# A change to a kernel

A Trainium2 kernel in raw Bass. Each change is traced through the code before it is run; then its result is given, and at the end why.

## The inputs

From the reference program:

~~~python
D_MODEL = 1024
BATCH = 1
SEQ = 512
DEPTH = 2
CHUNK = 64
Q_BLOCK = 128
MIX_WIDTH = D_MODEL
FOX_HEADS = 8
FOX_HEAD_DIM = 64
FOX_WIDTH = FOX_HEADS * FOX_HEAD_DIM
RET_HEADS = 4
RET_HEAD_DIM = 128
RET_WIDTH = RET_HEADS * RET_HEAD_DIM
IN_WIDTH = 3 * FOX_WIDTH + FOX_HEADS + 4 * RET_WIDTH
ROPE_BASE = 10000.0
N_GROUPS = 4
EXPERTS_PER_GROUP = 8
N_EXPERTS = N_GROUPS * EXPERTS_PER_GROUP
TOP_K_INNER = 2
D_EXPERT = D_MODEL // 2
DISPATCH_BLOCK = 128
RMS_EPS = 1e-6
kernel_name = 'hybrid_fox_retnet_hmoe_trunk'
_drawn_inputs = setup_inputs
def setup_inputs(seed: int = 0) -> dict:
    key = jax.random.key(seed)
    ks = jax.random.split(key, 14)
    f32 = jnp.float32
    def nrm(k, shape, scale):
        return jax.random.normal(k, shape, f32) * scale
    return {
        'x': nrm(ks[0], (BATCH, SEQ, D_MODEL), 1.0),
        'norm_mix_w': 1.0 + nrm(ks[1], (DEPTH, D_MODEL), 0.1),
        'w_in': nrm(ks[2], (DEPTH, D_MODEL, IN_WIDTH), D_MODEL ** -0.5),
        'fox_forget_b': jax.random.uniform(ks[3], (DEPTH, FOX_HEADS), f32, 1.0, 3.0),
        'w_out': nrm(ks[4], (DEPTH, MIX_WIDTH, D_MODEL), MIX_WIDTH ** -0.5),
        'norm_ffn_w': 1.0 + nrm(ks[5], (DEPTH, D_MODEL), 0.1),
        'w_router_group': nrm(ks[6], (DEPTH, D_MODEL, N_GROUPS), D_MODEL ** -0.5),
        'b_router_group': nrm(ks[7], (DEPTH, N_GROUPS), 0.01),
        'w_router_expert': nrm(ks[8], (DEPTH, D_MODEL, N_EXPERTS), D_MODEL ** -0.5),
        'b_router_expert': nrm(ks[9], (DEPTH, N_EXPERTS), 0.01),
        'w_expert_gate': nrm(ks[10], (DEPTH, N_EXPERTS, D_MODEL, D_EXPERT), D_MODEL ** -0.5),
        'w_expert_up': nrm(ks[11], (DEPTH, N_EXPERTS, D_MODEL, D_EXPERT), D_MODEL ** -0.5),
        'w_expert_down': nrm(ks[12], (DEPTH, N_EXPERTS, D_EXPERT, D_MODEL), D_EXPERT ** -0.5),
        'norm_final_w': 1.0 + nrm(ks[13], (D_MODEL,), 0.1),
    }
def setup_inputs(seed=0):
    import zlib
    import numpy as np
    out = dict(_drawn_inputs(seed))
    spreads = {}
    factors = {'b_router_group': 3.272}
    for name, (base, spread) in spreads.items():
        noise = np.random.default_rng([zlib.crc32(name.encode()), seed]).standard_normal(out[name].shape)
        drawn = base * np.exp(spread * noise) if base else spread * noise
        out[name] = __import__('jax').numpy.asarray(drawn.astype(out[name].dtype))
    for name, factor in factors.items():
        out[name] = (out[name] * factor).astype(out[name].dtype)
    return out
~~~

## The kernel

This version passes the check below. Parts that the changes do not touch are left out, as marked.

~~~python
import numpy as np
import concourse.bass as bass
from concourse import mybir
from contextlib import ExitStack
F32 = mybir.dt.float32
F32R = mybir.dt.float32r
I16 = mybir.dt.int16
I32 = mybir.dt.int32
ALU = mybir.AluOpType
ACT = mybir.ActivationFunctionType
AX = mybir.AxisListType
P = 128
DEPTH, T, D = 2, 512, 1024
NT = T // P
KC = D // P
FH, FD = 8, 64
RH, RD = 4, 128
CHUNK = 64
NG, EPG, TOPK = 4, 8, 2
NE = NG * EPG
DE = D // 2
EPS = 1e-6
ROPE_BASE = 10000.0
NEG = -3.0e38
SLOTS = 64
N_SMALL = 6 * DEPTH + 2 * (DEPTH - 1)
MAXBLK = T // SLOTS
NOV = max(k for k in range(NE * MAXBLK)
          if min(k, NE) * (SLOTS + 1) + max(k - NE, 0) * SLOTS <= T * TOPK)
NMORE = NOV + NOV % 2
NCOL = NE + NMORE
EMPTY = 2 * T
assert T & (T - 1) == 0
EXPERT = 2 * KC * DE + (DE // P) * D
RING = 3
TAIL = NE % RING or RING
SLAB = KC * P
# ... lines 38 to 45 left out
RAW, CUT = 2, 3
WR0 = 2 * EXPERT
WS0 = WR0 + RAW * SLAB
FP = FH // 2
# ... lines 50 to 54 left out
PLEN = P * NT * (NT + 1) // 2
# ... lines 56 to 60 left out
AREA = CS0 + 2 * T
# ... lines 62 to 75 left out
def pblk(qb):
    return P * qb * (qb + 1) // 2
def tblk(j):
    return sum(T - P * i for i in range(j))
def const_layout():
    parts = [("ident", P), ("mask", P), ("ones", P), ("lower", P), ("slot", P),
             ("g", NG), ("o", EPG), ("over", MAXBLK - 1), ("step", MAXBLK - 1), ("blk", NMORE),
             ("row", TOPK * NT), ("off", 1), ("eps", 1), ("one", 1), ("head", FH)]
    at, out = 0, {}
    for name, n in parts:
        out[name] = (at, at + n)
        at += n
    return out, at
CONST, NCONST = const_layout()
# ... lines 90 to 92 left out
    def put(name, v):
        c[:, CONST[name][0]:CONST[name][1]] = v
# ... lines 95 to 123 left out
KINDS = ("fq", "fk", "fv", "rq", "rk", "rv", "rg")
FF_COL = 3 * FH * FD
UNITS = ([("ff",)] + [(kind, i) for kind in ("fv", "rv") for i in range(4)]
         + [(kind, i) for i in range(4) for kind in ("fq", "fk")]
         + [(kind, i) for kind in ("rq", "rk", "rg") for i in range(4)])
COLUMN = {("ff",): FF_COL}
COLUMN.update({(kind, i): 512 * n + (0 if kind in ("fv", "rv") else P * i) + (FH if n >= 3 else 0)
               for n, kind in enumerate(KINDS) for i in range(4)})
NU = len(UNITS)
def steps():
    out = [("normT", c) for c in range(KC)]
    first = 1 + 8 + 4
    out += UNITS[:first]
    for n, unit in enumerate(UNITS[first:]):
        m, j = n // NT, n % NT
        out += [("S", m, j), unit]
        if m:
            out += [("PT", 2 * m - 2, j), ("PT", 2 * m - 1, j)]
            if j:
                out += [("PV", m - 1, j - 1)]
            elif m > 1:
                out += [("PV", m - 2, NT - 1)]
    last = [("PT", FH - 2), ("PT", FH - 1)]
    out += [("RS", 0, 0), ("RS", 0, 1)] + [(*h, 0) for h in last] + [("PV", FP - 2, 3), ("RS", 0, 2)]
    out += [(*h, 1) for h in last] + [("PV", FP - 1, 0)]
    out += [(*h, 2) for h in last] + [("RS", 0, 3), ("PV", FP - 1, 1)]
    out += [(*h, 3) for h in last] + [("ws", 0), ("ws", 1), ("RS", 1, 0), ("PV", FP - 1, 2), ("RS", 1, 1), ("PV", FP - 1, 3)]
    out += [("RS", 1, 2), ("RS", 1, 3)]
    out += [("RV", 0), ("mh", 0), ("mh", 1), ("ws", 2)] + [("RS", 2, j) for j in range(NT)] + [("ml", 0), ("ml", 1)]
    out += [("RV", 1), ("RN", 0), ("mh", 2), ("mh", 3), ("ws", 3), ("ws", 4)]
    out += [("RS", 3, j) for j in range(NT)] + [("ml", 2), ("ml", 3)]
    out += [("RV", 2), ("RN", 1), ("mh", 4), ("ws", 5), ("ml", 4)]
    out += [("RV", 3), ("RN", 2), ("mh", 5), ("ws", 6), ("ws", 7), ("ml", 5), ("begin", 0, 0), ("RN", 3)]
    out += [("begin", 0, 1), ("mh", 6), ("ml", 6), ("begin", 1, 0), ("begin", 1, 1), ("mh", 7), ("ml", 7)]
    for i in range(4):
        for stage in range(3):
            at = out.index(("gate", i, stage - 1) if stage else ("rg", i)) + 2
            while out[at][0] not in ("S", "PT", "RS") or out[at][2] % 2:
                at += 1
            out.insert(at, ("gate", i, stage))
    out += [("wo", 0, 0), ("wo", 0, 1), ("wo", 1, 0), ("wo", 1, 1), ("fT", 0, 0), ("fT", 0, 1),
            ("wo", 2, 0), ("wo", 2, 1), ("lg", 0, 0), ("lg", 0, 1), ("fT", 1, 0), ("fT", 1, 1), ("wo", 3, 0),
            ("fT", 2, 0), ("fT", 2, 1), ("lg", 1, 0), ("lg", 1, 1), ("fT", 3, 0), ("lg", 2, 0), ("lg", 2, 1),
            ("lg", 3, 0), ("wo", 3, 1), ("fT", 3, 1), ("lg", 3, 1), ("rank",), ("table",), ("wtab",)]
    return out
STEPS = steps()
def banks():
    acc, uses, where = 0, [0] * 8, {}
    for s in STEPS + [("more",)]:
        kind = s[0]
        if kind in ("gate", "mh", "ml", "ws"):
            continue
        if kind == "begin":
            s = ("wo", *s[1:])
        if kind in ("S", "fv", "rv"):
# ... lines 179 to 188 left out
        if kind == "PT":
            b = 4 + s[1] % 2
        elif kind == "PV":
            s = ("O", s[1])
            b = 6 + s[1] % 2
        elif kind == "normT":
            b = s[1]
        elif kind == "RS":
            b = 2 + (s[2] if s[1] else s[2] % 2)
        elif kind == "RV":
            b = 6 + s[1] % 2
        elif kind == "RN":
            b = 4 + s[1] % 2
        elif kind == "lg":
# ... lines 203 to 215 left out
        elif s not in where:
# ... lines 217 to 222 left out
WHERE, USES = banks()
def trunk_kernel(nc, x, norm_mix_w, w_in, fox_forget_b, w_out, norm_ffn_w, w_router_group, b_router_group,
                 w_router_expert, b_router_expert, w_expert_gate, w_expert_up, w_expert_down, norm_final_w,
                 const, rope, decay, number, out):
    with ExitStack() as ctx:
        def sb(name, shape, dt=F32):
            return ctx.enter_context(nc.sbuf_tensor(name, shape, dt))
        def sem(name):
            return ctx.enter_context(nc.semaphore(name))
        rows_dram = nc.dram_tensor("rows", [2 * T, 512], F32, kind="Internal").ap()
# ... lines 233 to 253 left out
        def k(name):
            return kst[:, CONST[name][0]:CONST[name][1]]
        def at(start, n, parts=P):
            return area[0:parts, start:start + n]
        def split(name, start, shape):
            return nc.alloc_sbuf_tensor_at(name, [P, *shape], F32R, offset=area_base + 4 * start)
# ... lines 260 to 270 left out
        rg = at(RG0, RH * T).rearrange("p (h t) -> p h t", h=RH)
# ... lines 272 to 280 left out
        probT = [at(PT0, PLEN), at(MX0 + FP * T, PLEN)]
# ... lines 282 to 297 left out
        def rt(*shape):
            n = int(np.prod(shape))
            v = at(free[0], n)
            free[0] += n
            if len(shape) == 1:
                return v
            names = "abcd"[:len(shape)]
            return v.rearrange(f"p ({' '.join(names)}) -> p {' '.join(names)}",
                               **{c: s for c, s in zip(names, shape)})
        def rt_one_pass(name, *shape):
            start = -(-free[0] // 8) * 8
            free[0] = start + int(np.prod(shape))
            return split(name, start, list(shape))
# ... lines 311 to 339 left out
        bank = [ctx.enter_context(nc.psum_tensor(f"bank{i}", [P, 512], F32)) for i in range(8)]
        full = [sem(f"bank{i}_full") for i in range(8)]
        freed = [sem(f"bank{i}_free") for i in range(8)]
        s_const, s_small = sem("const_loaded"), sem("small_loaded")
        s_first = sem("first_layer_small_loaded")
# ... lines 345 to 350 left out
        s_mh, s_ml = sem("mixed_hi_ready"), sem("mixed_lo_ready")
        s_decay, s_rope = sem("decay_loaded"), sem("rope_loaded")
        s_fz = sem("forget_gate_abs_ready")
        s_fl = sem("forget_gate_ln_ready")
        s_ffc = sem("forget_sums_ready")
        s_fz0 = sem("forget_rows_cleared")
        s_fhi, s_flo = sem("forget_sums_hi_ready"), sem("forget_sums_lo_ready")
        s_vm = sem("value_slab_done")
        s_rstd = sem("rstd_ready")
        s_xn = sem("xn_ready")
        s_max = sem("row_max_ready")
        s_exp = sem("exp_done")
        s_prob = sem("prob_ready")
        s_swap = sem("rope_swapped")
        s_rot = sem("rope_done")
        s_gabs = sem("gate_abs_ready")
        s_gln = sem("gate_ln_ready")
        s_glog = sem("gate_log_sigmoid_ready")
        s_gexp = sem("gate_sigmoid_ready")
        s_gate = sem("gate_done")
        s_sd = sem("decayed_scores_ready")
        s_ro = sem("retention_out_ready")
        s_sq = sem("retention_square_ready")
        s_rln = sem("retention_rstd_ready")
        s_ret = sem("retention_done")
        s_xmid = sem("x_after_mixer")
        s_rstd2 = sem("ffn_rstd_ready")
        s_xn2 = sem("ffn_xn_ready")
        s_rows = [sem(f"rows{i}_saved") for i in range(2)]
        s_rtw = sem("router_weights_scaled")
        s_sums = sem("sums_rounded")
        s_rin = sem("router_exp_asked")
        s_rexp = sem("router_exp_done")
        s_hot = sem("choices_ready")
        s_tabin = sem("one_hots_of_experts_ready")
        s_hots = sem("one_hots_of_slots_ready")
        s_tab = sem("tables_ready")
        s_wtin, s_wt = sem("slot_weight_one_hots_ready"), sem("slot_weights_ready")
        s_xgz = sem("gathered_rows_cleared")
        s_morein = sem("more_one_hots_ready")
        s_more = sem("further_tables_ready")
        s_wb = sem("ffn_weight_spread")
        s_w = [[sem(f"slot{s}_{n}_loaded") for n in ("gate_up_a", "gate_up_b", "down")] for s in range(RING)]
        s_gi = sem("gathers_issued")
        s_gat = [sem(f"rows_gathered{i}") for i in range(3)]
        s_xtf, s_xt = sem("block_transposed"), sem("block_input_ready")
        s_gh = sem("gate_up_half_done")
# ... lines 398 to 414 left out
        def result(name, layer):
            b, n = WHERE[name]
            return b, layer * USES[b] + n + 1
        def is_full(eng, name, layer):
            b, n = result(name, layer)
            eng.wait_ge(full[b], n)
        def is_taken(eng, name, layer):
            b, n = result(name, layer)
            eng.wait_ge(freed[b], 2 * n)
        def may_fill(eng, name, layer):
            b, n = result(name, layer)
            if not isinstance(n, int) or n > 1:
                eng.wait_ge(freed[b], 2 * (n - 1))
        def spread_use(layer, e, t):
            return 2 * (layer * NE + e) + t // 2 + 1
        block = ctx.enter_context(nc.Block())
        @block.sync
        def _(sp):
# ... lines 433 to 451 left out
            def load_norms(l):
                if l:
                    sp.dma_start(nmw[:, l, :], norm_mix_w[l].rearrange("(c p) -> p c", p=P),
                                 allow_slow_non_contiguous=True).then_inc(s_small, 16)
                    sp.dma_start(fgb[:, l:l + 1], fox_forget_b[l].rearrange("(h a) -> h a", a=1)
                                 ).then_inc(s_small, 16)
                sp.dma_start(nfw[:, l, :], norm_ffn_w[l].rearrange("(c p) -> p c", p=P),
                             allow_slow_non_contiguous=True).then_inc(s_small, 16)
                sp.dma_start(nfe[:, l, :].rearrange("p (h j) -> p h j", h=2),
                             norm_ffn_w[l].rearrange("(h p j) -> p h j", h=2, j=4)).then_inc(s_small, 16)
            def load_router(l):
                sp.dma_start(rtw[:, l, :, 0:NG], w_router_group[l].rearrange("(c p) n -> p c n", p=P)
                             ).then_inc(s_small, 16)
                sp.dma_start(rtw[:, l, :, NG:], w_router_expert[l].rearrange("(c p) n -> p c n", p=P)
                             ).then_inc(s_small, 16)
                sp.dma_start(rtb[:, l, 0:NG], b_router_group[l:l + 1, :].broadcast_to([P, NG])
                             ).then_inc(s_small, 16)
                sp.dma_start(rtb[:, l, NG:], b_router_expert[l:l + 1, :].broadcast_to([P, NE])
                             ).then_inc(s_small, 16)
            def down_rows(layer, e):
                return w_expert_down[layer, bass.ds(e, 1), :, :].rearrange("a (b p j) n -> p (a b) (j n)", b=2, p=P)
            def load_rows(layer, e, slot, half, i):
                c0, c1 = KC // 2 * half, KC // 2 * (half + 1)
                weight = (w_expert_gate, w_expert_up)[i]
                sp.dma_start(wexp[slot][0][:, i, c0:c1, :].rearrange("p c n -> p (c n)"),
                             weight[layer, bass.ds(e, 1), P * c0:P * c1, :]
                             .rearrange("a (p c) n -> p (a c n)", p=P)).then_inc(s_w[slot][half], 16)
            def load_gate_up(layer, e, slot):
                for half in range(2):
                    for i in range(2):
                        load_rows(layer, e, slot, half, i)
            def load_down(layer, e, slot):
                sp.dma_start(wexp[slot][1].rearrange("p (b j) n -> p b (j n)", b=2), down_rows(layer, e)
                             ).then_inc(s_w[slot][2], 16)
            for layer in range(DEPTH):
# ... lines 487 to 503 left out
                        load_norms(n // 2 - 6)
                def load_w_out(i):
                    sp.dma_start(wo[i], w_out[layer, :, 512 * i:512 * (i + 1)].rearrange("(c p) n -> p c n", p=P)
                                 ).then_inc(s_wo[i], 16)
                is_full(sp, UNITS[-1], layer)
                for half in range(2):
                    load_w_out(half)
                for half in range(2):
                    load_rows(layer, 0, 0, half, 1)
                sp.wait_ge(s_ret, RH * (layer + 1))
                load_gate_up(layer, 1, 1)
                load_down(layer, 1, 1)
                is_full(sp, ("wo", 3, 0), layer)
                for half in range(2):
                    load_rows(layer, 0, 0, half, 0)
                for half in range(2):
                    load_rows(layer, 2, 2, half, 0)
                is_full(sp, ("wo", 3, 1), layer)
                for i in range(2):
                    sp.wait_ge(s_rows[i], 16 * (NT // 2) * (layer + 1))
                load_down(layer, 0, 0)
                sp.wait_ge(s_gi, layer * NE + 2)
                for half in range(2):
                    load_rows(layer, 2, 2, half, 1)
                load_down(layer, 2, 2)
                def load_expert(e, slot):
                    for half, used in enumerate((s_gh, s_gu)):
                        sp.wait_ge(used, e + (layer * NE - RING + 1))
                        for i in range(2):
                            load_rows(layer, e, slot, half, i)
                    sp.wait_ge(s_yf, e + (layer * NE - RING + 1))
                    load_down(layer, e, slot)
                for e in range(RING, NE):
                    load_expert(e, e % RING)
                sp.wait_ge(s_yf, (layer + 1) * NE - 2)
                if layer + 1 < DEPTH:
                    for n in range(RAW):
                        load_slab(layer + 1, n)
                else:
                    sp.dma_start(at(FW0, D), norm_final_w.rearrange("(a n) -> a n", a=1).broadcast_to([P, D])
                                 ).then_inc(s_fw, 16)
                sp.wait_ge(s_more, layer + 1)
                n_more = sp.value_load(ovn[0:1, 0:1], min_val=0, max_val=NOV)
# ... lines 547 to 568 left out
        def _(pool):
            for layer in range(DEPTH):
# ... lines 571 to 584 left out
                for t in range(NT):
                    pool.wait_ge(s_xn2, layer * NT + t + 1)
                    dst = rows_dram.rearrange("(h r) n -> r h n", h=2)[t * P:(t + 1) * P, :, :]
                    pool.dma_start(dst, xn2[t % 2].rearrange("p (h n) -> p h n", h=2)).then_inc(s_rows[t % 2], 16)
                pool.wait_ge(s_ret, RH * (layer + 1))
                nc.gpsimd.memset(at(XG0, 3 * 512), 0.0).then_inc(s_xgz, 1)
                pool.wait_ge(s_xgz, layer + 1)
# ... lines 592 to 594 left out
                def gather(e):
                    pool.indirect_dma_start(out=xg[e % 3], out_offset=None, in_=rows_dram,
                                            in_offset=bass.IndirectOffsetOnAxis(ap=gath[:, e:e + 1], axis=0),
                                            bounds_check=2 * T - 1, oob_is_err=False).then_inc(s_gat[e % 3], 16)
                    pool.sem_inc(s_gi, 1)
                for e in range(RING):
# ... lines 601 to 629 left out
        def _(act):
            chain = [0]
            def link(ins):
                chain[0] += 1
                ins.then_inc(s_act, 1)
                act.wait_ge(s_act, chain[0])
            def rstd(src, t, junk, sig):
                link(nc.scalar.activation(junk, src, ACT.Square, accum_out=stat[:, t:t + 1]))
                link(nc.scalar.activation(stat[:, 8 + t:9 + t], stat[:, t:t + 1], ACT.Ln, bias=k("eps"),
                                          scale=1.0 / D))
                nc.scalar.activation(stat[:, 16 + t:17 + t], stat[:, 8 + t:9 + t], ACT.Exp, scale=-0.5
                                     ).then_inc(sig, 1)
# ... lines 642 to 646 left out
            for layer in range(DEPTH):
                def split_slab(n, layer=layer):
                    g = layer * NU + n
                    act.wait_ge(s_slab[g % RAW], 16 * (g // RAW + 1))
                    nc.scalar.activation(w_hi[g % CUT][:, :, :], slab[g % RAW], ACT.Copy).then_inc(s_whi, 1)
                for t in range(NT):
                    if layer == 0:
# ... lines 654 to 658 left out
                if layer == 0:
                    for n in range(RAW):
                        split_slab(n)
                    for i, name in enumerate(("lower", "ones")):
                        nc.scalar.activation(sums[:, i, :], k(name), ACT.Copy).then_inc(s_sums, 1)
                    nc.scalar.activation(head[:, :], k("head"), ACT.Copy).then_inc(s_sums, 1)
                    act.wait_ge(s_first, 32)
                else:
# ... lines 667 to 669 left out
                for s in STEPS:
# ... lines 671 to 684 left out
                    elif kind == "fq":
                        b, n = result(s, layer)
                        is_full(act, s, layer)
                        nc.scalar.activation(qT[:, s[1], :], bank[b][:, :], ACT.Copy, scale=FD ** -0.5
                                             ).then_inc(freed[b], 2)
                    elif kind in ("fv", "rv"):
                        if s == ("fv", 1):
                            act.wait_ge(s_ffc, layer + 1)
                            act.wait_ge(s_fz0, layer + 1)
                            for i in (0, 64):
                                nc.scalar.activation(forget[i:i + FH, :], negc, ACT.Copy).then_inc(s_fhi, 1)
                        if s[1] == 3:
                            dst = fv if kind == "fv" else rv
                            for t in range(NT):
                                b, n = result(("v", kind, t), layer)
                                is_full(act, ("v", kind, t), layer)
                                nc.scalar.activation(dst[:, t, :], bank[b][:, :], ACT.Copy).then_inc(freed[b], 2)
                    elif kind in ("rq", "rk"):
                        b, n = result(s, layer)
# ... lines 704 to 712 left out
                    elif kind == "rg":
                        b, n = result(s, layer)
                        is_full(act, s, layer)
                        nc.scalar.activation(rg[:, s[1], :], bank[b][:, :], ACT.Copy).then_inc(freed[b], 2)
                    elif kind == "gate" and s[2] == 0:
                        buf = tmp[s[1] % 2]
# ... lines 719 to 737 left out
                    elif kind == "PT":
                        h, j = s[1], s[2]
                        b, n = result(s, layer)
                        is_full(act, s, layer)
                        nc.scalar.activation(probT[h % 2][:, tblk(j):tblk(j) + T - P * j], bank[b][:, P * j:T], ACT.Copy
                                             ).then_inc(freed[b], 2)
                    elif kind == "PV" and s[2] == NT - 1:
                        m = s[1]
                        b, n = result(("O", m), layer)
                        is_full(act, ("O", m), layer)
                        nc.scalar.activation(mixed[:, m, :], bank[b][:, :], ACT.Copy).then_inc(freed[b], 2)
                    elif kind == "ws":
                        half, c = s[1] // 4, 2 * (s[1] % 4)
                        act.wait_ge(s_wo[half], 16 * (layer + 1))
                        nc.scalar.activation(wo_hi[half][:, c:c + 2, :], wo[half][:, c:c + 2, :], ACT.Copy
                                             ).then_inc(s_woh, 1)
                    elif kind == "mh":
                        m = s[1]
                        if m < FH // 2:
                            is_taken(act, ("O", m), layer)
                        else:
                            act.wait_ge(s_ret, RH * layer + m - FH // 2 + 1)
                        nc.scalar.activation(mix_hi[:, m, :], mixed[:, m, :], ACT.Copy).then_inc(s_mh, 1)
                    elif kind == "RV":
                        r = s[1]
                        b, n = result(s, layer)
                        is_full(act, s, layer)
                        if r < 2:
                            act.wait_ge(s_gate, RH * (layer + 1))
                        else:
                            act.wait_ge(s_ret, layer * RH + r - 1)
                        nc.scalar.activation(tmp[r % 2], bank[b][:, :], ACT.Square).then_inc(s_sq, 1)
                        nc.scalar.activation(probT[0][:, T * (r % 2):T * (r % 2 + 1)], bank[b][:, :], ACT.Copy
                                             ).then_inc(freed[b], 2)
                    elif kind == "RN":
                        r = s[1]
                        b, n = result(s, layer)
                        is_full(act, s, layer)
                        m = mixed[:, RH + r, :]
                        link(nc.scalar.activation(m, bank[b][:, :], ACT.Ln, bias=k("eps"), scale=1.0 / RD))
                        nc.scalar.activation(m, m, ACT.Exp, scale=-0.5).then_inc(s_rln, 1)
                    elif kind == "wo" and s[2] == 1:
                        t = s[1]
                        act.wait_ge(s_xmid, layer * NT + t + 1)
                        if t >= 2:
                            act.wait_ge(s_rows[t % 2], 16 * (layer * (NT // 2) + t // 2))
                        rstd(xres[:, t, :], t, xn2[t % 2], s_rstd2)
                    if s in UNITS and UNITS.index(s) + CUT < NU:
                        if kind in ("fv", "rv"):
                            if s[1] < 3:
                                act.wait_ge(s_vm, layer * 6 + (0 if kind == "fv" else 3) + s[1] + 1)
                        else:
                            is_full(act, s, layer)
                        split_slab(UNITS.index(s) + CUT)
                act.wait_ge(s_rin, 2 * layer + 1)
# ... lines 793 to 797 left out
                def expert(e):
# ... lines 799 to 808 left out
                    act.wait_ge(s_yf, g)
                    nc.scalar.activation(y_hi[e % 2][:, :], bank[3][:, :], ACT.Copy, scale=slot_w[:, e:e + 1]
                                         ).then_inc(s_yh, 1)
                for e in range(NE - 1):
# ... lines 813 to 816 left out
                with act.If(n_more > 0):
                    with act.Fori(0, NOV) as j:
                        with act.If(n_more > j):
                            act.wait_ge(o["gate_up"], j + 1)
                            nc.scalar.activation(sg, bank[1][:, 0:256], ACT.Silu).then_inc(o["silu"], 1)
                            act.wait_ge(o["down"], j + 1)
                            nc.scalar.activation(y_hi[1][:, :], bank[3][:, :], ACT.Copy,
                                                 scale=slot_w[:, bass.ds(j + NE, 1)]).then_inc(o["out_hi"], 1)
                expert(NE - 1)
# ... lines 826 to 830 left out
        def _(dve):
            chain = [0]
            def link(ins):
                chain[0] += 1
                ins.then_inc(s_dve, 1)
                dve.wait_ge(s_dve, chain[0])
            tt, ts, red = nc.vector.tensor_tensor, nc.vector.tensor_scalar, nc.vector.tensor_reduce
            def ffn_rows(layer, t):
                dve.wait_ge(s_rstd2, layer * NT + t + 1)
                ts(xn2[t % 2].rearrange("p (h j q) -> p h j q", h=2, j=4),
                   xres[:, t, :].rearrange("p (h q j) -> p h j q", h=2, j=4), stat[:, 16 + t:17 + t], None, ALU.mult
                   ).then_inc(s_xn2, 1)
            def over(v, n):
                return v.unsqueeze(1).broadcast_to([P, n, v.shape[1]])
            def each(v, n):
                return v.unsqueeze(len(v.shape)).broadcast_to([*v.shape, n])
            def first_of(scores, best, index, onehot, scratch, n):
                link(tt(scratch, scores, each(best, n), ALU.is_equal))
                link(tt(scratch, scratch, over(index, NT), ALU.mult))
                link(red(i1, scratch, AX.X, ALU.min))
                link(tt(onehot, over(index, NT), each(i1, n), ALU.is_equal))
            a12f = a12.rearrange("p k t g e -> p k t (g e)")
            def picked(i, v):
                link(tt(rsel, a12f, v, ALU.mult))
                link(red(pick[:, i, :, :], rsel, AX.X, ALU.add))
                return pick[:, i, :, :].rearrange("p k t -> p (k t)")
            def rows_of(layer, name, c0, c1):
                b, n = result(name, layer)
                is_full(dve, name, layer)
                ts(gath[:, c0:c1], bank[b][:, 0:c1 - c0], k("off"), None, ALU.add).then_inc(freed[b], 1)
                return ts(slot_tok[:, c0:c1], bank[b][:, 0:c1 - c0], float(EMPTY), None, ALU.add)
            def slot_weights(layer):
# ... lines 863 to 870 left out
                is_full(dve, ("wtab",), layer)
                nc.vector.tensor_copy(slot_w[:, 0:NE], bank[b][:, 0:NE]).then_inc(freed[b], 2)
                is_taken(dve, ("wtab",), layer)
                dve.sem_inc(s_wt, 1)
            def route(layer):
# ... lines 876 to 905 left out
                b, n = result(("table",), layer)
                rows_of(layer, ("table",), 0, NE).then_inc(freed[b], 1)
                is_taken(dve, ("table",), layer)
                dve.sem_inc(s_tab, 1)
            def normalise(layer, t):
                dve.wait_ge(s_rstd, layer * NT + t + 1)
                ts(xn_mix[:, t, :], xres[:, t, :], stat[:, 16 + t:17 + t], None, ALU.mult).then_inc(s_xn, 1)
            def final_rows(t):
                if t == 1:
                    dve.wait_ge(s_fw, 16)
                dve.wait_ge(s_rstd, DEPTH * NT + t + 1)
                nc.vector.scalar_tensor_tensor(out=at(FN0 + t * D, D), in0=xres[:, t, :], scalar=stat[:, 16 + t:17 + t],
                                               in1=at(FW0, D), op0=ALU.mult, op1=ALU.mult).then_inc(s_fin, 1)
            def further(layer):
                b, n = result(("rank",), layer)
                nc.vector.tensor_copy(cnt, bank[b][:, NT * NE:(NT + 1) * NE]).then_inc(freed[b], 2)
                is_taken(dve, ("rank",), layer)
                link(tt(cmp_ov, each(cnt, MAXBLK - 1), over(k("over"), NE), ALU.is_ge))
# ... lines 924 to 945 left out
            for layer in range(DEPTH):
# ... lines 947 to 952 left out
                for s in STEPS:
                    kind = s[0]
                    if kind == "normT":
# ... lines 956 to 958 left out
                        nc.vector.scalar_tensor_tensor(out=h_lo[:, c, :], in0=bank[b][:, :],
                                                       scalar=nmw[:, layer, c:c + 1], in1=h_hi[:, c, :].bitcast(F32),
                                                       op0=ALU.mult, op1=ALU.subtract).then_inc(freed[b], 2)
                    elif kind == "ff":
                        b, n = result(s, layer)
                        is_full(dve, s, layer)
                        z, az, ln = at(PB0, T, FH), at(PB0 + T, T, FH), at(PB0 + 2 * T, T, FH)
                        ts(z, bank[b][0:FH, :], fgb[:, layer:layer + 1], None, ALU.add).then_inc(freed[b], 2)
                        is_taken(dve, s, layer)
                        link(ts(at(PB0 + 3 * T, T, FH), z, -1.0, None, ALU.mult))
# ... lines 969 to 975 left out
                    elif kind == "fk":
                        b, n = result(s, layer)
                        is_full(dve, s, layer)
                        nc.vector.tensor_copy(kT[:, s[1], :], bank[b][:, :]).then_inc(freed[b], 2)
                    elif s == ("fv", 2):
                        dve.wait_ge(s_fhi, 2 * (layer + 1))
# ... lines 982 to 984 left out
                    elif kind in ("rq", "rk"):
# ... lines 986 to 990 left out
                        dve.wait_ge(s_swap, 2 * (rot + 1))
                        tt(dst, bank[b][:, :], cos, ALU.mult).then_inc(freed[b], 2)
                        link(tt(tmp[rot % 2], tmp[rot % 2], sin, ALU.mult))
                        is_taken(dve, s, layer)
                        tt(dst, dst, tmp[rot % 2], ALU.add).then_inc(s_rot, 1)
                        rot += 1
                    elif kind == "gate":
# ... lines 998 to 1005 left out
                        if s[2] == 0:
                            is_taken(dve, ("rg", i), layer)
                            if i >= 2:
                                dve.wait_ge(s_gate, layer * RH + i - 1)
                            stt(out=buf, in0=g, scalar=-1.0, in1=g, op0=ALU.mult, op1=ALU.min).then_inc(s_gabs, 1)
                        elif s[2] == 1:
# ... lines 1012 to 1014 left out
                        else:
                            dve.wait_ge(s_gexp, done)
                            tt(g, g, buf, ALU.mult).then_inc(s_gate, 1)
                    elif kind == "S":
                        m, qb = s[1], s[2]
                        heads = [(2 * m + i, srow + i + 1) for i in range(2)]
                        srow += 2
                        for h, row in heads:
                            b, n = result(("S", h, qb), layer)
                            is_full(dve, ("S", h, qb), layer)
                            diag = bank[b][:, P * qb:P * (qb + 1)]
                            link(tt(diag, diag, k("mask"), ALU.add))
                            red(rowsum[:, row % 2:row % 2 + 1], bank[b][:, 0:P * (qb + 1)], AX.X, ALU.max, negate=True
                                ).then_inc(s_max, 1)
                        for h, row in heads:
                            b, n = result(("S", h, qb), layer)
                            dve.wait_ge(s_exp, row)
                            dve.sem_inc(freed[b], 2)
                            share = rowsum[:, 4 + row % 2:5 + row % 2]
                            link(nc.vector.reciprocal(share, rowsum[:, 2 + row % 2:3 + row % 2]))
                            pr = prob[h % 4][:, pblk(qb):pblk(qb) + P * (qb + 1)]
                            ts(pr, pr, share, None, ALU.mult).then_inc(s_prob, 1)
                    elif kind == "RS":
                        r, j = s[1], s[2]
                        b, n = result(s, layer)
                        if r == 0 and j == 0:
                            dve.wait_ge(s_decay, 16 * (layer + 1))
                        is_full(dve, s, layer)
                        tt(prob[r % 2][:, tblk(j):tblk(j) + T - P * j], bank[b][:, P * j:T], dk[:, r, 0:T - P * j],
                           ALU.mult).then_inc(freed[b], 2)
                    elif kind == "ml":
                        m = s[1]
                        dve.wait_ge(s_mh, layer * KC + m + 1)
                        tt(mix_lo[:, m, :], mixed[:, m, :], mix_hi[:, m, :].bitcast(F32), ALU.subtract
                           ).then_inc(s_ml, 1)
                    elif kind == "RN":
                        r = s[1]
                        b, n = result(s, layer)
                        dve.wait_ge(s_rln, layer * RH + r + 1)
                        dve.sem_inc(freed[b], 2)
                        y, m = probT[0][:, T * (r % 2):T * (r % 2 + 1)], mixed[:, RH + r, :]
                        link(tt(y, y, rg[:, r, :], ALU.mult))
                        tt(m, m, y, ALU.mult).then_inc(s_ret, 1)
                    elif kind == "wo":
                        t, half = s[1], s[2]
                        if t and half:
                            ffn_rows(layer, t - 1)
                        b, n = result(s, layer)
                        is_full(dve, s, layer)
                        xs = xres[:, t, 512 * half:512 * (half + 1)]
                        tt(xs, xs, bank[b][:, :], ALU.add).then_inc(freed[b], 2)
                        if half:
                            is_taken(dve, ("wo", t, 0), layer)
                            is_taken(dve, s, layer)
                            dve.sem_inc(s_xmid, 1)
                    elif kind == "fT":
                        t, half = s[1], s[2]
                        b, n = result(s, layer)
                        is_full(dve, s, layer)
                        nc.vector.tensor_copy(hT2[t % 2][:, 4 * half:4 * (half + 1), :],
                                              bank[b][:, :].rearrange("p (c t) -> p c t", c=4)).then_inc(freed[b], 2)
                        if t == NT - 1 and half:
                            ffn_rows(layer, t)
                    elif kind == "lg" and s[2]:
                        t = s[1]
                        b, n = result(s[:2], layer)
                        is_full(dve, s[:2], layer)
                        dve.wait_ge(s_rstd2, layer * NT + t + 1)
                        nc.vector.scalar_tensor_tensor(out=lgt[:, t, :], in0=bank[b][:, 0:NG + NE],
                                                       scalar=stat[:, 16 + t:17 + t], in1=rtb[:, layer, :],
                                                       op0=ALU.mult, op1=ALU.add).then_inc(freed[b], 2)
                        if t == NT - 1:
                            is_taken(dve, s[:2], layer)
                route(layer)
                def take_input(e):
                    dve.wait_ge(s_xtf, layer * NE + e + 1)
                    tt(at(XT0, 512), bank[0][:, :], wbig_flat, ALU.mult).then_inc(s_xt, 1)
                def gated_product():
                    return tt(hh.rearrange("p (j q) -> p j q", j=2), sg.rearrange("p (q j) -> p j q", j=2),
                              bank[1][:, 256:512].rearrange("p (q j) -> p j q", j=2), ALU.mult)
                def low_part(e, weight):
                    return nc.vector.scalar_tensor_tensor(out=y_lo[e % 2][:, :], in0=bank[3][:, :], scalar=weight,
                                                          in1=y_hi[e % 2][:, :].bitcast(F32), op0=ALU.mult,
                                                          op1=ALU.subtract)
                def slot_one_hot(e, token):
                    return ts(onehot[e % 2][:, :], tokn[:, :], token, None, ALU.is_equal)
                def add_spread(e, t):
                    for half in range(2):
                        i = 2 * (t % 2) + half
                        u = spread_use(layer, e, t)
                        if u > 2:
                            dve.wait_ge(s_sa[i], u - 2)
                        dve.wait_ge(s_sf[i], u)
                        xs = xres[:, t, 512 * half:512 * (half + 1)]
                        tt(xs, xs, bank[4 + i][:, :], ALU.add).then_inc(s_sa[i], 1)
# ... lines 1110 to 1179 left out
        def _(pe):
            mm, tr = nc.tensor.matmul, nc.tensor.transpose
            ident = k("ident")
            def table(o, hot_col, n, ready=None):
                for i in range(TOPK * NT):
                    if ready is not None and i % NT == 0:
                        pe.wait_ge(s_hots, ready + i // NT + 1)
                    last = mm(o[:, 0:n], hot_slot[:, i, :], hot_col[:, i, 0:n], start=(i == 0),
                              stop=(i == TOPK * NT - 1))
                return last
            def weight_table(o, hot_col):
                for i in range(TOPK * NT):
                    last = mm(o, hot_slot[:, i, :].bitcast(F32), hot_col[:, i, :], start=(i == 0),
                              stop=(i == TOPK * NT - 1))
                return last
            pe.wait_ge(s_const, 32)
            for layer in range(DEPTH):
                srow = layer * FH * NT
                for s in STEPS:
# ... lines 1199 to 1305 left out
                    elif kind == "RN":
                        pe.wait_ge(s_sq, layer * RH + s[1] + 1)
                        last = mm(o[:, :], k("ones"), tmp[s[1] % 2], start=True, stop=True)
                    elif kind in ("begin", "wo"):
# ... lines 1310 to 1361 left out
                def input_transpose(e):
                    pe.wait_ge(s_gat[e % 3], 16 * (layer * per(e % 3) + e // 3 + 1))
                    for j in range(4):
                        last = tr(bank[0][:, P * j:P * (j + 1)], xg[e % 3][:, P * j:P * (j + 1)], ident)
                    last.then_inc(s_xtf, 1)
                def spread(parity, t):
                    for w_, part in enumerate((y_hi[parity], y_lo[parity])):
                        for half in range(2):
                            rows = slice(SLOTS * half, SLOTS * (half + 1))
                            yield mm(bank[4 + 2 * (t % 2) + half][:, :], onehot[parity][rows, P * t:P * (t + 1)],
                                     part[rows, :], start=(w_ == 0), stop=(w_ == 1))
                def spread_block(e, tiles):
                    g = layer * NE + e + 1
                    pe.wait_ge(s_oh, g)
                    pe.wait_ge(s_yl, g)
                    for t in tiles:
                        for half in range(2):
                            u = spread_use(layer, e, t)
                            if u > 1:
                                pe.wait_ge(s_sa[2 * (t % 2) + half], u - 1)
                        made = list(spread(e % 2, t))
                        for half in range(2):
                            made[2 + half].then_inc(s_sf[2 * (t % 2) + half], 1)
                def gate_up(slot, before_half=None):
                    w = wexp[slot][0]
                    for c in range(KC):
                        if before_half is not None and c % (KC // 2) == 0:
                            before_half(c // (KC // 2))
                        for half in range(2):
                            last = mm(bank[1][SLOTS * half:SLOTS * (half + 1), :], xT[:, c % 4, c // 4, :],
                                      w[:, :, c, 256 * half:256 * (half + 1)], start=(c == 0), stop=(c == KC - 1))
                        if before_half is not None and c == KC // 2 - 1:
                            last.then_inc(s_gh, 1)
                    return last
                def hidden_transpose():
                    for j in range(2):
                        last = tr(bank[2][:, P * j:P * (j + 1)], hh[:, P * j:P * (j + 1)], ident)
                    return last
                def down(slot):
                    w = wexp[slot][1]
                    for c in range(4):
                        for half in range(2):
                            last = mm(bank[3][SLOTS * half:SLOTS * (half + 1), :], hx[:, c % 2, c // 2, :],
                                      w[:, c, 512 * half:512 * (half + 1)], start=(c == 0), stop=(c == 3))
                    return last
                def per(i):
                    return len(range(i, NE, RING))
# ... lines 1409 to 1470 left out
_INS = ["x", "norm_mix_w", "w_in", "fox_forget_b", "w_out", "norm_ffn_w", "w_router_group", "b_router_group",
        "w_router_expert", "b_router_expert", "w_expert_gate", "w_expert_up", "w_expert_down", "norm_final_w"]
def kernel(**inputs):
# ... lines 1474 to 1479 left out
    for name, a in [(n, _np.ascontiguousarray(inputs[n])) for n in _INS] + list(constants().items()):
        arrays[f"in_{name}_dram"] = a
        args[name] = nc.dram_tensor(f"in_{name}_dram", a.shape, _mybir.dt.from_np(a.dtype), kind="ExternalInput").ap()
    args["out"] = nc.dram_tensor("out_dram", (1, T, D), F32, kind="ExternalOutput").ap()
# ... lines 1484 to 1487 left out
~~~

## The check

Each version is built for the chip and then run in the instruction-level simulator with its race detector on. The run must end, and the outputs must be finite and agree with the reference within bounds. A version can fail by a data race, a semaphore race, a deadlock, NaN or inf, wrong values, a read of memory that it has not written, or a refusal by the build. The simulator fills memory that was never written with NaN and refuses most reads of bytes that still belong to an earlier tile. The race detector takes semaphore waits and drains, with what follows from them, as order. Queue order serves between TensorE's matmuls and transposes, except in the row-tile case below; on another engine it does not order a compute instruction's write after an earlier compute instruction's read, whatever the distance. It also counts as data races, when nothing orders them, two engines on one PSUM bank and 32-partition quadrant, reads included; two matmuls from different row tiles of one tiling mode into one bank and quadrant; and two Pool instructions in which different Q7 cores both read or both write the same 16 partitions, the cores being counted from each operand's start partition. A wait on an engine's compute instruction covers its earlier compute instructions. Most reads of SBUF or PSUM bytes last written under another tensor's name are refused, padding included.

## Change 1, to the kernel above

~~~diff
--- before.py
+++ after.py
@@ -144,17 +144,18 @@
             elif m > 1:
                 out += [("PV", m - 2, NT - 1)]
     last = [("PT", FH - 2), ("PT", FH - 1)]
-    out += [("RS", 0, 0), ("RS", 0, 1)] + [(*h, 0) for h in last] + [("PV", FP - 2, 3), ("RS", 0, 2)]
+    out += [("mh", 0), ("mh", 1), ("ml", 0), ("ml", 1)]
+    out += [("RS", 0, 0), ("RS", 0, 1)] + [(*h, 0) for h in last] + [("PV", FP - 2, 3), ("RS", 0, 2), ("mh", 2), ("ml", 2)]
     out += [(*h, 1) for h in last] + [("PV", FP - 1, 0)]
     out += [(*h, 2) for h in last] + [("RS", 0, 3), ("PV", FP - 1, 1)]
     out += [(*h, 3) for h in last] + [("ws", 0), ("ws", 1), ("RS", 1, 0), ("PV", FP - 1, 2), ("RS", 1, 1), ("PV", FP - 1, 3)]
+    out += [("mh", 3), ("ws", 2)]
     out += [("RS", 1, 2), ("RS", 1, 3)]
-    out += [("RV", 0), ("mh", 0), ("mh", 1), ("ws", 2)] + [("RS", 2, j) for j in range(NT)] + [("ml", 0), ("ml", 1)]
-    out += [("RV", 1), ("RN", 0), ("mh", 2), ("mh", 3), ("ws", 3), ("ws", 4)]
-    out += [("RS", 3, j) for j in range(NT)] + [("ml", 2), ("ml", 3)]
-    out += [("RV", 2), ("RN", 1), ("mh", 4), ("ws", 5), ("ml", 4)]
-    out += [("RV", 3), ("RN", 2), ("mh", 5), ("ws", 6), ("ws", 7), ("ml", 5), ("begin", 0, 0), ("RN", 3)]
-    out += [("begin", 0, 1), ("mh", 6), ("ml", 6), ("begin", 1, 0), ("begin", 1, 1), ("mh", 7), ("ml", 7)]
+    out += [("RV", 0), ("ws", 3)] + [("RS", 2, j) for j in range(NT)] + [("ml", 3)]
+    out += [("RV", 1), ("RN", 0), ("mh", 4), ("ws", 4)] + [("RS", 3, j) for j in range(NT)] + [("ml", 4)]
+    out += [("RV", 2), ("RN", 1), ("mh", 5), ("ws", 5), ("ml", 5)]
+    out += [("RV", 3), ("RN", 2), ("ws", 6), ("mh", 6), ("ml", 6), ("begin", 0, 0), ("RN", 3), ("ws", 7)]
+    out += [("begin", 0, 1), ("mh", 7), ("ml", 7), ("begin", 1, 0), ("begin", 1, 1)]
     for i in range(4):
         for stage in range(3):
             at = out.index(("gate", i, stage - 1) if stage else ("rg", i)) + 2
@@ -369,7 +370,7 @@
         s_gexp = sem("gate_sigmoid_ready")
         s_gate = sem("gate_done")
         s_sd = sem("decayed_scores_ready")
-        s_ro = sem("retention_out_ready")
+        s_rvg = sem("retention_gated")
         s_sq = sem("retention_square_ready")
         s_rln = sem("retention_rstd_ready")
         s_ret = sem("retention_done")
@@ -522,7 +523,7 @@
                 for i in range(2):
                     sp.wait_ge(s_rows[i], 16 * (NT // 2) * (layer + 1))
                 load_down(layer, 0, 0)
-                sp.wait_ge(s_gi, layer * NE + 2)
+                sp.wait_ge(s_gat[0], 16 * (layer * len(range(0, NE, 3)) + 1))
                 for half in range(2):
                     load_rows(layer, 2, 2, half, 1)
                 load_down(layer, 2, 2)
@@ -767,8 +768,6 @@
                         else:
                             act.wait_ge(s_ret, layer * RH + r - 1)
                         nc.scalar.activation(tmp[r % 2], bank[b][:, :], ACT.Square).then_inc(s_sq, 1)
-                        nc.scalar.activation(probT[0][:, T * (r % 2):T * (r % 2 + 1)], bank[b][:, :], ACT.Copy
-                                             ).then_inc(freed[b], 2)
                     elif kind == "RN":
                         r = s[1]
                         b, n = result(s, layer)
@@ -1053,8 +1052,19 @@
                         dve.wait_ge(s_rln, layer * RH + r + 1)
                         dve.sem_inc(freed[b], 2)
                         y, m = probT[0][:, T * (r % 2):T * (r % 2 + 1)], mixed[:, RH + r, :]
-                        link(tt(y, y, rg[:, r, :], ALU.mult))
+                        dve.wait_ge(s_rvg, layer * RH + r + 1)
                         tt(m, m, y, ALU.mult).then_inc(s_ret, 1)
+                    elif kind == "RV":
+                        r = s[1]
+                        b, n = result(s, layer)
+                        is_full(dve, s, layer)
+                        dve.wait_ge(s_gate, RH * (layer + 1))
+                        if r >= 2:
+                            dve.wait_ge(s_ret, layer * RH + r - 1)
+                        tt(probT[0][:, T * (r % 2):T * (r % 2 + 1)], bank[b][:, :], rg[:, r, :], ALU.mult).then_inc(s_rvg, 1)
+                        dve.wait_ge(s_sq, layer * RH + r + 1)
+                        dve.wait_ge(s_rvg, layer * RH + r + 1)
+                        dve.sem_inc(freed[b], 2)
                     elif kind == "wo":
                         t, half = s[1], s[2]
                         if t and half:
~~~

### Trace

1. The hunks, in order.
- Hunk 1, `steps()`: `mh`/`ml` 0 and 1 move ahead of `("RS", 0, 0)`, and `mh`/`ml` 2 follow `("RS", 0, 2)`. `mh` 3 to 7, `ml` 3 to 7 and `ws` 2 to 7 are placed anew. It touches `mixed`, `mix_hi`, `mix_lo`, `wo_hi`, `s_mh`, `s_ml`, `s_woh`, `s_wo`, `s_ret`, and the gate placement loop.
- Hunk 2: `s_ro` is replaced by `s_rvg`.
- Hunk 3, sync queue: the wait on `s_gi` becomes a wait on `s_gat[0]`.
- Hunk 4, ScalarE `RV`: the Copy of `bank[b]` into `probT[0]` goes, with its `then_inc(freed[b], 2)`.
- Hunk 5, VectorE: `RN` loses its linked product with `rg` and waits on `s_rvg`. A new `RV` branch reads `bank[b]` and `rg`, writes `probT[0]`, and increments `s_rvg` and `freed[b]`.

2. The readers of the `RV` bank. `banks()` gives `b = 6 + s[1] % 2`: banks 6, 7, 6, 7 for r = 0 to 3. Each bank is `[P, 512]` F32. Before the change only ScalarE read it, by Square and then Copy. Now two engines do.
- ScalarE: `is_full(act, s, layer)`, a wait on `s_gate` or `s_ret`, then `activation(tmp[r % 2], bank[b][:, :], ACT.Square).then_inc(s_sq, 1)`.
- VectorE: `is_full(dve, s, layer)`, waits on `s_gate` and `s_ret`, then `tt(probT[0][...], bank[b][:, :], rg[:, r, :], ALU.mult).then_inc(s_rvg, 1)`.
Both cover all 128 partitions, so all four quadrants.

3. Does anything order the Square and the `tt`? Layer 0, r = 0, bank 6.
- ScalarE waits for `full[6]` and `s_gate >= 4`. VectorE waits for the same `full[6]` count and the same `s_gate >= 4`.
- `dve.wait_ge(s_sq, 1)` stands after the `tt`. It guards `sem_inc(freed[b], 2)` only.
- ScalarE has no wait on `s_rvg`. A chain through `s_ret >= 1` exists, since `RN` 0 follows the `tt`, but ScalarE first waits for that at `("mh", 4)`, after the Square.
- Earlier VectorE waits on ScalarE: `s_mh` up to 3 at `("ml", 2)` and `s_gexp`. Both come from ScalarE instructions ahead of the Square in the step list; the gate stages must be, since the Square waits for `s_gate >= 4`. A wait on an engine's compute instruction covers its earlier compute instructions, not later ones.
- Earlier ScalarE waits on VectorE: `s_gate >= 4`, raised by `tt(g, g, buf, ALU.mult)`, which precedes the `RV` `tt`.
- Through TensorE: the matmul behind `full[6]` precedes both reads, and the `RN` matmul waits on `s_sq` afterwards.
No chain joins the two reads in either direction.

4. The other trips. For r = 1, bank 7: waits `full[7]` and `s_gate >= 4` on both. VectorE has by then waited `s_sq >= 1` and `s_mh >= 4`, which cover the Square of r = 0 and `("mh", 3)`, not the Square of r = 1. For r = 2, bank 6: both wait `s_ret >= 1`. For r = 3, bank 7: both wait `s_ret >= 2`. In layer 1, r = 3, the values are `s_gate >= 8`, `s_ret >= 6`, and `s_sq >= 8` after the `tt`. The Trainium skill, page "PSUM — Partial Sum Buffer", states that two engines on one bank and quadrant at once raise a collision error, ScalarE reading against VectorE reading included, and that guarding must go by bank and quadrant. The check counts such a pair as a data race. All eight trips hold an unordered pair.

5. Is `("RV", 0)` reached, or does a moved `mh` hang first? `("mh", m)` for m < 4 does `is_taken(act, ("O", m), layer)`, met by ScalarE's own Copy at `("PV", m, 3)`. `UNITS` has 1 + 8 + 8 + 12 = 29 entries, `first` = 13, so n runs 0 to 15 and m 0 to 3. `("PV", m - 2, NT - 1)` comes at j = 0: `("PV", 0, 3)` at n = 8, `("PV", 1, 3)` at n = 12. Both precede `("mh", 0)` and `("mh", 1)`. `("PV", 2, 3)` is two places before `("mh", 2)`, and `("PV", 3, 3)` is directly before `("mh", 3)`. Each wait follows its increment in ScalarE's program.

6. `mh` 4 to 7 wait `s_ret >= m - 3`. `("mh", 4)` follows `("RN", 0)`, 5 follows `("RN", 1)`, 6 follows `("RN", 2)`, 7 follows `("RN", 3)`. `("ml", m)` waits `s_mh >= m + 1`; `mh` and `ml` both still run 0 to 7 in order, and `ws` 0 to 7 too, so the counts keep their meaning.

7. Do the earlier writes of `mix_hi` and `mix_lo` land on bytes still in use? They now happen while `PT`, `PV` and `RS` steps are live. The placement of these tensors is left out. The TensorE waits of `begin` and `wo` are left out too, so `("ws", 7)` and `("mh", 7)` after `("begin", 0, 0)` cannot be tested.

8. Gate placement. `("rg", 3)` is the unit at n = 15, followed by `("PT", 4, 3)`, `("PT", 5, 3)`, `("PV", 2, 2)`. The search starts at `("PT", 5, 3)`, skips odd j and the new `mh`/`ml` entries by the first clause, so `out[at][2]` is never taken on a pair. Stage 0 lands before `("RS", 0, 0)`, stage 1 before `("PT", 6, 0)`, stage 2 before `("PT", 7, 0)`. `s_gate` reaches 4 well before `("RV", 0)`.

9. The write of `probT[0]` moves to VectorE. Who used those bytes last? TensorE's `PV` reads of head 6, which precede the `RV` matmul in its queue; `is_full(dve, s, layer)` covers them. For r = 2 and 3 the earlier reader is `tt(m, m, y)` of r − 2, covered by `s_ret >= r - 1`. `RN` reads `y` after `s_rvg >= r + 1`. The width is 2T = 1024 against `PLEN` = 128·10 = 1280. `rg` is final at `s_gate >= 4`. One PSUM input and one SBUF input from partition 0 is legal. `freed[b]` still gains 2 per use, after both `s_sq` and `s_rvg`. The product y = bank · gate is unchanged.

10. Hunk 3. `len(range(0, 32, 3))` = 11, matching `per(0)`. The wait is 16 in layer 0 and 192 in layer 1: the first gather into `xg[0]` has landed. That gather follows routing and needs neither of the loads behind the wait as far as printed. The next increment of `s_gat[0]` is gather 3, whose guard is left out, so whether 192 or 16 could be passed by another increment is not shown. This lies after the mixer.

11. Hunk 2. No printed line names `s_ro`; a use in omitted lines is not shown.

12. Weighing. The pair of step 3 is certain on every schedule, first on bank 6 at `("RV", 0)` of layer 0, and steps 5 and 8 show no hang before it. Step 7 is open and earlier; an overlap there would be a race or a stale-name read. Step 10 is open and later. The forecast is a data race: ScalarE's Square and VectorE's `tt` reading one PSUM bank unordered.

Verdict before the run: it fails with a data race (chance of passing: 4 in 100).

### Result

The version failed with a data race.

~~~text
PsumBankConflict: PSUM bank conflict (core 0): DVE READ(bank6) and the earlier Activation READ(bank6) both use PSUM bank 6, partitions 0-31, and nothing orders them: the earlier instruction is Activation instruction #178 and engine DVE is only synchronized with Activation instructions through #172.
Prior Instruction I-1896 : ACT Activation wait:S[gate_done]>=4 out=[dt.float32@area_set+44800:[[46848, 128], [1, 512]]] in=[dt.float32@bank6_set:[[512, 128], [1, 512]], 0, 1, 0] func=ActivationFunctionType.Square  update:S[retention_square_ready]++1
Current Instruction I-3271 : DVE TensorTensor wait:S[gate_done]>=4 out=[dt.float32@area_set+43520:[[46848, 128], [1, 512]]] in=[dt.float32@bank6_set:[[512, 128], [1, 512]], dt.float32@area_set+20480:[[46848, 128], [1, 512]]] op=AluOpType.mult  update:S[retention_gated]++1
~~~

## Trying a fix

Step 3 found this. ACT instruction #178 (I-1896) is the Square, and DVE I-3271 is the product, both on bank 6; DVE had only reached #172. The `s_sq` wait stands one line too late. A repair must place it before the `tt`, which mends all eight trips.

~~~diff
--- before.py
+++ after.py
@@ -1062,6 +1062,6 @@
                         if r >= 2:
                             dve.wait_ge(s_ret, layer * RH + r - 1)
+                        dve.wait_ge(s_sq, layer * RH + r + 1)
                         tt(probT[0][:, T * (r % 2):T * (r % 2 + 1)], bank[b][:, :], rg[:, r, :], ALU.mult).then_inc(s_rvg, 1)
-                        dve.wait_ge(s_sq, layer * RH + r + 1)
                         dve.wait_ge(s_rvg, layer * RH + r + 1)
                         dve.sem_inc(freed[b], 2)
~~~

The Square of the same r now finishes before VectorE reads the bank, in every trip. No hang follows: the Square never waits for `s_rvg`, and its `s_ret` counts come from earlier `RN` steps. Counts and space stay as they were. The remaining risk is a second fault hidden until now, in the moved `mh`, `ml` and `ws` writes against left-out placements, or in the new `s_gat[0]` wait. A pass is the likelier outcome. Chance of passing: 80 in 100.

The patched version passed the check.

The run confirms the repair within the check: with the `s_sq` wait ahead of the `tt`, the race is gone and no second fault showed. It was not run on a chip. In the try, "DVE had only reached #172" means that DVE was synchronized with Activation instructions through #172. The try's "must" is too strong: a wait of the Square on `s_rvg` would order the same two reads the other way (not tried). The patch gives up only the overlap of the two reads, which the bank rule forbids. The passing run does not prove the other hunks one by one.

## Why change 1 failed

The rule comes from the Trainium skill, page "PSUM — Partial Sum Buffer": accesses by two engines to one bank and quadrant must be kept apart, reads included. Before the change, ScalarE alone read each `RV` result, by Square and then Copy, so no second engine's read was there to collide with. By that page, overlapping reads on a chip would raise a collision error with status 1004 and mostly return wrong data (not run on a chip).

The trace in hindsight. Step 3 decided it, and step 4 supplied the rule. The lists of earlier waits in step 3 are not complete: VectorE's wait on `s_fhi` is one that they miss. It too covers only ScalarE instructions ahead of the Square, so the finding holds.

Steps 7, 10 and 11 rested on left-out lines and were left open. The patched version keeps the new step order and the `s_gat[0]` wait, and it passes the check. This settles steps 7 and 10 for the simulator only: no overlap on `mix_hi` or `mix_lo` and no semaphore race on `s_gat[0]` was reported. Step 11 is settled because the kernel was built without `s_ro`.

To carry over. When two engines access the same quadrant of one PSUM bank, reads included, check that a wait, direct or through other engines, puts one access after the completion of the other. A shared wait on the producer, or a wait placed after the read to guard the release of the bank, does not order the two.
